# A change to a kernel

A Trainium2 kernel in Tile. Each change is traced through the code before it is run; then its result is given, and at the end why.

## The inputs

From the reference program:

~~~python
D_MODEL = 1024
BATCH = 1
SEQ = 512
DEPTH = 2
CTX_LEN = 256
GRID_W = 64
HEAD_DIM = 64
MIX_DIM = D_MODEL
NORM_EPS = 1e-6
RWKV_HEADS = D_MODEL // 4 // HEAD_DIM
RWKV_DIM = RWKV_HEADS * HEAD_DIM
RWKV_W_LORA = 64
RWKV_A_LORA = 64
RWKV_G_LORA = 128
RWKV_COLS = 3 * RWKV_DIM + 2 * RWKV_W_LORA + 2 * RWKV_A_LORA + RWKV_G_LORA
RWKV_GN_EPS = 64e-5
MLA_HEADS = D_MODEL // 2 // HEAD_DIM
MLA_NOPE = 64
MLA_ROPE = 32
MLA_V = HEAD_DIM
MLA_QK = MLA_NOPE + MLA_ROPE
MLA_Q_RANK = D_MODEL // 2
MLA_KV_RANK = D_MODEL // 4
MLA_DIM = MLA_HEADS * MLA_V
MLA_COLS = MLA_Q_RANK + MLA_KV_RANK + MLA_ROPE
Q_BLOCK = 128
ROPE_BASE = 10000.0
MLSTM_HEADS = D_MODEL // 4 // HEAD_DIM
MLSTM_QK = HEAD_DIM // 2
MLSTM_V = HEAD_DIM
MLSTM_DIM = MLSTM_HEADS * MLSTM_V
MLSTM_CHUNK = 64
GATE_SOFTCAP = 15.0
MLSTM_COLS = 2 * MLSTM_HEADS * MLSTM_QK + 2 * MLSTM_DIM + 4 * MLSTM_HEADS
IN_COLS = RWKV_COLS + MLA_COLS + MLSTM_COLS
FFN_HIDDEN = -(-8 * D_MODEL // (3 * 256)) * 256
~~~

The reference program's inputs, by name, type and shape:

~~~text
x: float32 [1, 512, 1024]
c: float32 [1, 1024]
ctx: float32 [1, 256, 1024]
c_ctx: float32 [1024]
mod_w: float32 [2, 1024, 6144]
mod_b: float32 [2, 6144]
norm1_g: float32 [2, 1024]
norm2_g: float32 [2, 1024]
w_in: float32 [2, 1024, 2736]
w_out: float32 [2, 1024, 1024]
ffn_w_in: float32 [2, 1024, 5632]
ffn_w_out: float32 [2, 2816, 1024]
rwkv_mu: float32 [2, 1152]
rwkv_w0: float32 [2, 2, 256]
rwkv_w2: float32 [2, 2, 64, 256]
rwkv_a0: float32 [2, 2, 256]
rwkv_a2: float32 [2, 2, 64, 256]
rwkv_g2: float32 [2, 128, 256]
rwkv_k_k: float32 [2, 256]
rwkv_k_a: float32 [2, 256]
rwkv_r_k: float32 [2, 4, 64]
rwkv_ln_g: float32 [2, 256]
rwkv_ln_b: float32 [2, 256]
mla_q_norm_g: float32 [2, 512]
mla_w_uq: float32 [2, 512, 768]
mla_kv_norm_g: float32 [2, 256]
mla_w_ukv: float32 [2, 256, 1024]
mla_q_qknorm_g: float32 [2, 96]
mla_k_qknorm_g: float32 [2, 96]
mlstm_conv_w: float32 [2, 3, 256]
mlstm_conv_b: float32 [2, 256]
mlstm_i_b: float32 [2, 2, 4]
mlstm_f_b: float32 [2, 2, 4]
mlstm_norm_g: float32 [2, 256]
~~~

## The kernel

This version passes the check below. Parts that the changes do not touch are left out, as marked.

~~~python
import math
from contextlib import ExitStack
import numpy as np
import concourse.bass as bass
import concourse.tile as tile
from concourse import mybir
from concourse._compat import with_exitstack
F32 = mybir.dt.float32
F32R = mybir.dt.float32r
I32 = mybir.dt.int32
AF = mybir.ActivationFunctionType
ALU = mybir.AluOpType
AX = mybir.AxisListType
PSUM = bass.MemoryType.PSUM
DRAM = bass.MemoryType.DRAM
P = 128
D = 1024
KD = D // P
TL, TC = 512, 256
T = TL + TC
NT = T // P
DEPTH = 2
FH = 2816
KF = FH // P
PARTS = (8, 7, 7)
EPS = 1e-6
GN_EPS = 64e-5
CDEC = 0.5 * math.exp(-0.5)
QK_SCALE = 96.0 ** -0.5
MAGIC = float(0x5F3759DF)
N_IN = 22
COLS = {}
# ... lines 33 to 38 left out
N_COL = _n
MOD_PE = [m for k in range(KD) for m in (k, KD + k)]
MOD_DVE = [(0, m) for m in range(16, 48)] + [(1, m) for m in range(48)]
def constants():
# ... lines 43 to 58 left out
    c["c_maskn"] = np.tile(-0.5 * (s > t), (2, 1)).astype(f)
    lev = [(s // l == t // l) & (s % l < l // 2) & (t % l >= l // 2) for l in (32, 64)]
    c["c_lev"] = np.tile(np.stack(lev, 1), (2, 1, 1)).astype(f)
    c["c_id16"] = np.tile(np.eye(16, dtype=f)[None], (P, 1, 1))
# ... lines 63 to 65 left out
    c["c_r64"] = np.tile((np.arange(256) % 64 != 0).astype(f), (P, 1))
# ... lines 67 to 76 left out
def pack(inp):
# ... lines 78 to 80 left out
    def cm(w, width=P):
        *b, K, M = w.shape
        w = w.reshape(*b, K // P, P, M // width, width)
        n = len(b)
        return np.ascontiguousarray(w.transpose(*range(n), n + 2, n + 1, n, n + 3))
    def km(w):
        *b, K, M = w.shape
        n = len(b)
        return np.ascontiguousarray(w.reshape(*b, K // P, P, M).transpose(*range(n), n + 1, n, n + 2))
    o["xT"] = km(np.concatenate([a["x"][0], a["ctx"][0]], 0).T)
    o["cT"] = km(np.stack([a["c"][0], a["c_ctx"]], 1))
    mw = a["mod_w"]
    o["mod_p"] = cm(mw[0])[MOD_PE]
    o["mod_d"] = np.stack([np.ascontiguousarray(mw[l, :, m * P:m * P + P].T) for l, m in MOD_DVE])
    o["cB"] = np.broadcast_to(np.stack([a["c"][0], a["c_ctx"]], 0), (P, 2, D)).copy()
# ... lines 96 to 101 left out
    def heads(v, axis):
        s = v.shape
        v = v.reshape(*s[:axis], 2, 2, 64, *s[axis + 1:])
        return np.swapaxes(v, axis, axis + 1).reshape(s)
    wo = a["w_out"]
    o["w_out"] = cm(np.concatenate([heads(wo[:, :256], 1), wo[:, 256:]], 1))
    fi = cm(a["ffn_w_in"])
    o["ffn_in"] = np.ascontiguousarray(np.stack([fi[:, :KF], fi[:, KF:]], 2))
# ... lines 110 to 113 left out
    o["w2"] = a["rwkv_w2"].reshape(DEPTH, P, 256)
    o["a2"] = a["rwkv_a2"].reshape(DEPTH, P, 256)
    o["g2"] = np.ascontiguousarray(heads(a["rwkv_g2"], 2))
    col = lambda v: v.reshape(DEPTH, -1, P).transpose(0, 2, 1)
    vec = {"g1": a["norm1_g"], "g2": a["norm2_g"], "mu": a["rwkv_mu"], "w0": a["rwkv_w0"], "a0": a["rwkv_a0"],
           "kk": a["rwkv_k_k"], "ka": a["rwkv_k_a"], "rk": a["rwkv_r_k"], "lng": heads(a["rwkv_ln_g"], 1),
           "lnb": heads(a["rwkv_ln_b"], 1), "qn": a["mla_q_norm_g"], "kvn": a["mla_kv_norm_g"], "cw": a["mlstm_conv_w"],
           "cb": a["mlstm_conv_b"], "mn": a["mlstm_norm_g"]}
    o["cols"] = np.ascontiguousarray(np.concatenate([col(vec[n]) for n in COLS], 2).transpose(1, 0, 2))
    o["mod_b"] = np.ascontiguousarray(col(a["mod_b"]).transpose(1, 0, 2))
# ... lines 124 to 133 left out
def trunk(ctx, tc, I, out, dbg=None):
    nc = tc.nc
    pe, ve, ac, gp, sp = nc.tensor, nc.vector, nc.scalar, nc.gpsimd, nc.sync
    cst = ctx.enter_context(tc.tile_pool(name="cst", bufs=1))
    wp = ctx.enter_context(tc.tile_pool(name="wp", bufs=2))
    hp = ctx.enter_context(tc.tile_pool(name="hp", bufs=8))
    sm = ctx.enter_context(tc.tile_pool(name="sm", bufs=2))
    dr = ctx.enter_context(tc.tile_pool(name="dr", bufs=1, space=DRAM))
    def dump(name, ap):
        if dbg is not None and name in dbg:
            gp.dma_start(out=dbg[name], in_=ap)
    def const(name, pool=None):
        t = (pool or cst).tile(list(I[name].shape), F32, name=name, tag=name, bufs=1)
        sp.dma_start(out=t, in_=I[name])
        return t
    cT = const("cT")
# ... lines 150 to 153 left out
    ident, flip = idj[:, 0], idj[:, 1]
    ones1, hsel = sel[:, 0:1], sel[:, 1:3]
    rows = const("rows")
    kbs = const("c_kb")
# ... lines 158 to 164 left out
    one128 = cst.tile([P, P], F32, name="one128")
    gp.memset(one128, 1.0)
    idr = cst.tile([P, P], F32R, name="idr")
    ac.activation(idr, ident, AF.Copy)
    def col(l, name, j=0, n=1):
        a = COLS[name][0] + j
        return cols[:, l, a:a + n]
    def rsqrt(dst, src, w, tag):
        t = sm.tile([P, 24], F32, name="nwt" + tag, bufs=1)[:, :w]
        ve.tensor_scalar(dst.bitcast(I32), src.bitcast(I32), 1, None, ALU.logical_shift_right)
        ve.tensor_scalar(dst.bitcast(I32), dst.bitcast(I32), -1.0, MAGIC, ALU.mult, ALU.add)
        for _ in range(3):
            ve.tensor_tensor(t, dst, dst, ALU.mult)
            ve.scalar_tensor_tensor(t, t, -0.5, src, ALU.mult, ALU.mult)
            ve.scalar_tensor_tensor(dst, t, 1.5, dst, ALU.add, ALU.mult)
    def split(hi, lo, src):
        ac.activation(hi, src, AF.Copy)
        return ve.tensor_tensor(lo, src, hi.bitcast(F32), ALU.subtract)
    def weight(src, k, m):
        raw = wp.tile([P, 1024], F32, name="wr", bufs=2)[:, :k * m].rearrange("p (k m) -> p k m", m=m)
        hi = wp.tile([P, 1024], F32R, name="wh", bufs=2)[:, :k * m].rearrange("p (k m) -> p k m", m=m)
        lo = wp.tile([P, 1024], F32R, name="wl", bufs=2)[:, :k * m].rearrange("p (k m) -> p k m", m=m)
        sp.dma_start(out=raw, in_=src)
        split(hi, lo, raw)
        return hi, lo
    def pages(n, order=None):
        t = {k: hp.tile([P, 2, T], F32R, name="hpage") for k in order or range(n)}
        return [(t[k][:, 0], t[k][:, 1]) for k in range(n)]
    def mm3(o, a, b, start, stop):
        pe.matmul(o, a[0], b[0], start=start, stop=False)
        pe.matmul(o, a[0], b[1], start=False, stop=False)
        pe.matmul(o, a[1], b[0], start=False, stop=stop)
    KORD = (0, 1, 6, 7, 2, 3, 4, 5)
    def spans(nt):
        return ((0, TL), (TL, nt)) if nt > TL else ((0, nt),)
    def gemm(pool, parts, act, ranges, order=None):
        kl = [(h, lo, j, k0 + j) for h, lo, k0 in parts for j in order or range(h.shape[1])]
        for a, b in ranges:
            ps = pool.tile([P, 512], F32, name="gm")[:, :b - a]
            for i, (h, lo, j, k) in enumerate(kl):
                for n, (x, y) in enumerate(((h, 0), (h, 1), (lo, 0))):
                    pe.matmul(ps, x[:, j], act[k][y][:, a:b], start=(i == 0 and n == 0),
                              stop=(i == len(kl) - 1 and n == 2))
            yield ps, a, b
    sc = cst.tile([P, KD, 2], F32, name="sc")
    ac.activation(sc, cT, AF.Tanh, scale=0.5)
    ve.scalar_tensor_tensor(sc, sc, 1.0, cT, ALU.add, ALU.mult)
    ve.tensor_scalar(sc, sc, 0.5, None, ALU.mult)
    mods = [cst.tile([P, 48, 2], F32, name=f"mod{l}") for l in range(DEPTH)]
    gains = [cst.tile([P, 2, KD, 2], F32, name=f"gain{l}") for l in range(DEPTH)]
    def mod_pe(k, wk, bufs, pool):
        ps = pool.tile([P, 512], F32, name="mps")[:, :4].rearrange("p (m s) -> p m s", s=2)
        for i in range(2):
            w = wk.tile([P, KD, P], F32, name="wm", bufs=bufs)
            sp.dma_start(out=w, in_=I["mod_p"][2 * k + i])
            for j in range(KD):
                pe.matmul(ps[:, i], w[:, j], sc[:, j], start=(j == 0), stop=(j == KD - 1))
        m = slice(k, k + KD + 1, KD)
        ve.tensor_tensor(mods[0][:, m], ps, modb[:, 0, m].unsqueeze(2).to_broadcast([P, 2, 2]), ALU.add)
        gain(0, 0, k, k + 1)
    def silu_rows(wk):
        cb = wk.tile([P, 2, D], F32, name="cB", bufs=1)
        t = wk.tile([P, 2, D], F32, name="cT2", bufs=1)
        sp.dma_start(out=cb, in_=I["cB"])
        ac.activation(t, cb, AF.Tanh, scale=0.5)
        for s in range(2):
            ve.scalar_tensor_tensor(cb[:, s], t[:, s], 1.0, cb[:, s], ALU.add, ALU.mult)
        return cb, t
    def mod_dve(l, m, cb, t, wk, bufs):
        w = wk.tile([P, D], F32, name="wm", bufs=bufs)
        sp.dma_start(out=w, in_=I["mod_d"][MOD_DVE.index((l, m))])
        for s in ((1, 0) if l == 0 or m < 16 else (0,)):
            ve.tensor_tensor_reduce(out=t[:, s], in0=w, in1=cb[:, s], scale=0.5, scalar=modb[:, l, m:m + 1],
                                    op0=ALU.mult, op1=ALU.add, accum_out=mods[l][:, m, s:s + 1])
    def gain(l, which, a=0, b=KD):
        n = 1 if l == DEPTH - 1 and which == 1 else 2
        s = mods[l][:, 24 * which + 8 + a:24 * which + 8 + b, :n]
        g = col(l, ("g1", "g2")[which], a, b - a).unsqueeze(2).to_broadcast([P, b - a, n])
        ve.scalar_tensor_tensor(gains[l][:, which, a:b, :n], s, 1.0, g, ALU.add, ALU.mult)
    def norm_stat(ss, X, k, a, b, tmp):
        sq = tmp.tile([P, 512], F32, name="sq")[:, :b - a]
        ac.activation(sq, X[:, k, a:b], AF.Square)
        w = (b - a) // P
        for n in range(w):
            pe.matmul(ss[:, n:n + 1], sq[:, n * P:(n + 1) * P], ones1, start=(k == 0 and n == 0),
                      stop=(k == KD - 1 and n == w - 1))
    def norm_apply(l, which, X, h, ss, a, b, tmp, pm):
        s, w = int(a >= TL), (b - a) // P
        rs = sm.tile([P, 8], F32, name="rs")[:, :w]
        ms = sm.tile([P, 8], F32, name="ms")[:, :w]
        ve.tensor_scalar(ms, ss[:, :w], 1.0 / D, EPS, ALU.mult, ALU.add)
        rsqrt(rs, ms, w, "n")
        bc = pm.tile([P, 512], F32, name="psm")[:, :b - a]
        for n in range(w):
            pe.matmul(bc[:, n * P:(n + 1) * P], rs[:, n:n + 1].to_broadcast([P, P]), ident, start=True, stop=True)
        for k in range(KD):
            u = tmp.tile([P, 512], F32, name="hu", bufs=3)[:, :b - a]
            ve.tensor_tensor(u, X[:, k, a:b], bc, ALU.mult)
            ac.activation(u, u, AF.Identity, bias=mods[l][:, 24 * which + k, s:s + 1],
                          scale=gains[l][:, which, k, s:s + 1])
            split(h[k][0][:, a:b], h[k][1][:, a:b], u)
    def stat_banks(pm, n):
        return [pm.tile([P, 512], F32, name=f"ss{i}", bufs=1) for i in range(n)]
    zs = [dr.tile([N_IN - 8, P, T], F32, name=f"zs{l}") for l in range(DEPTH)]
    ktd = dr.tile([8, 96, T], F32, name="ktd")
    qtd = dr.tile([8, 96, T], F32, name="qtd")
    xs = dr.tile([P, KD, TL], F32, name="xs")
    def in_weight(l, m):
        return [(*weight(I["w_in"][l, m], KD, P), 0)]
    def pads(z):
        for i in (0, 513, 770):
            gp.memset(z[:, i:i + 1], 0.0)
    def shift(t, z, u, c, n):
        e = 769 if n > TL else 512
        ve.tensor_tensor(u[:, :e], z[:, 0:e], z[:, 2:e + 2], ALU.add)
        for a, b in ((0, TL), (TL, n)):
            if b > a:
                o = a + (a > 0)
                i = ve.scalar_tensor_tensor(t[:, a:b], u[:, o:o + b - a], c, t[:, a:b], ALU.mult, ALU.add)
        return i
    ORDER = ((4, 5, 0, 1, 2, 3), (5, 4, 3, 2, 1, 0))
    WK = [(p, j, slice(64 * j, 64 * j + 64), slice(64 - 64 * j, 128 - 64 * j)) for p in range(2) for j in range(2)]
    def joint(a0, a1):
        return bass.AP(tensor=a0.tensor, offset=a0.offset,
                       ap=[list(a0.ap[0]), [a1.offset - a0.offset, 2]] + [list(x) for x in a0.ap[1:]])
    def rwkv_in(l, ctx_out, h, rp, rq, tp, pm, pc, each):
        nt = T if ctx_out else TL
        der = rp.tile([P, 24], F32, name="der")
        mu = col(l, "mu", 0, 9)
# ... lines 294 to 297 left out
        vt, yt = (rp.tile([P, 2, T], F32, name=n) for n in ("vt", "yt"))
        rr, kx, kk = (rq.tile([P, 2, T], F32, name=n) for n in ("rr", "kx", "kk"))
        wa = [q.tile([P, T], F32, name="wa") for q in (rp, rq)]
        vx = tp.tile([P, 2, T], F32, name="vx", bufs=1)
        dst = [rr[:, 0], rr[:, 1], kx[:, 0], kx[:, 1], vx[:, 0], vx[:, 1], *wa]
        for m in (2, 3, 6, 7, 4, 5, 0, 1):
            n = nt if m in (0, 1) else T
            z = tp.tile([P, 772], F32, name="zp")
            pads(z)
            t = dst[m]
            for ps, a, b in gemm(pc, in_weight(l, m), h, spans(n)):
                o = 1 if a == 0 else 2
                ac.activation(z[:, a + o:b + o], ps, AF.Copy)
                ac.activation(t[:, a:b], ps, AF.Copy, scale=der[:, m:m + 1])
            u = tp.tile([P, 772], F32, name="zu")
# ... lines 313 to 316 left out
        ssk = pm.tile([P, 512], F32, name="psm")[:, :24].rearrange("p (n h) -> p n h", h=4)
        for p in range(2):
            sq = tp.tile([P, 772], F32, name="zu")
            ac.activation(sq[:, :T], kx[:, p], AF.Square, scale=col(l, "kk", p))
            for n in range(NT):
                pe.matmul(ssk[:, n, 2 * p:2 * p + 2], sq[:, n * P:(n + 1) * P], hsel, start=True, stop=True)
        ks = rp.tile([P, 24], F32, name="ks")
        kr = rp.tile([P, 24], F32, name="kr")
        ve.tensor_scalar(ks, ssk.rearrange("p n h -> p (n h)"), 1e-24, None, ALU.max)
        rsqrt(kr, ks, 24, "r")
        krr = tp.tile([P, 772], F32, name="zu")[:4, :T]
        for a, b in ((0, 4), (4, 6)):
            pk = pm.tile([P, 512], F32, name="psm")
# ... lines 330 to 332 left out
        for p in range(2):
            for a, b in ((0, 512), (512, T)):
                bc = pm.tile([P, 512], F32, name="psm")[:, :b - a]
                pe.matmul(bc, hrow[:, p], krr[:, a:b], start=True, stop=True)
                ve.scalar_tensor_tensor(kk[:, p, a:b], kx[:, p, a:b], col(l, "kk", p), bc, ALU.mult, ALU.mult)
        vt = vt[:, :, :].rearrange("p a (n b) -> p (a n) b", b=256)
        for n in range(NT):
            ps = pm.tile([P, 512], F32, name="psm")
# ... lines 341 to 344 left out
        bs = rp.tile([P, NT, 4], F32, name="bs")
        psb = pm.tile([P, 512], F32, name="psm")[:, :24].rearrange("p (n h) -> p n h", h=4)
        for p in range(2):
            rk = tp.tile([P, 772], F32, name="zu")
            ve.scalar_tensor_tensor(rk[:, :nt], rr[:, p, :nt], col(l, "rk", p), kx[:, p, :nt], ALU.mult, ALU.mult)
            for n in range(nn):
                pe.matmul(psb[:, n, 2 * p:2 * p + 2], rk[:, n * P:(n + 1) * P], hsel, start=True, stop=True)
        ve.tensor_copy(bs[:, :nn], psb[:, :nn])
        yt = yt[:, :, :].rearrange("p a (c b) -> p (a c) b", b=P)
        return rr, kx, kk, vt, yt, wa, bs, der
    def rwkv_scan(l, ctx_out, data, wk, pm, pc):
        rr, kx, kk, vt, yt, wa, bs, der = data
        hw = wk.tile([P, 8], F32, name="hw", bufs=1)
        ve.tensor_scalar(hw, cols[:, l, COLS["w0"][0]:COLS["a0"][1]], 0.5, None, ALU.mult)
        lora = wk.tile([P, 2, 256], F32, name="lora", bufs=1)
        for i, n in enumerate(("w2", "a2")):
            sp.dma_start(out=lora[:, i], in_=I[n][l])
        seen = set()
        S = wk.tile([P, 2, 2, 64], F32, name="st")
        gp.memset(S, 0.0)
        flat = lambda ap: ap.rearrange("p a b -> p (a b)")
        el = lambda: wk.tile([P, 2, 2, P], F32, name="el", bufs=4)
        q64 = lambda n, **k: wk.tile([P, 2, 2, 2, 64], F32, name=n, **k)
        f8 = lambda t: t[:, :, :, :, :].rearrange("p d a c b -> p (d a c) b")
        flat8 = lambda t: t[:, :, :, :, :].rearrange("p d a c b -> p (d a c b)")
        ps512 = lambda: pm.tile([P, 512], F32, name="psm")
        v8 = lambda t: t.rearrange("p (q b) -> p q b", b=64)
        b8 = lambda m: m.unsqueeze(1).to_broadcast([P, 8, 64])
        def prep(nd, has_y):
            tok = [slice(n * P, (n + 1) * P) for n in nd]
            both = lambda t: joint(t[:, :, tok[0]], t[:, :, tok[1]])
            def lowrank(i):
                t = el()
                ps = [ps512()[:, :256].rearrange("p (a t) -> p a t", a=2) for d in range(2)]
                for p in range(2):
                    for d in range(2):
                        hr = slice(64 * d, 64 * d + 64)
                        pe.matmul(ps[d][:, p], lora[hr, i, p * P:(p + 1) * P], wa[i][hr, tok[d]], start=True, stop=True)
                for d in range(2):
                    for p in range(2):
                        c = 4 * i + 2 * d + p
                        ac.activation(t[:, d, p], ps[d][:, p], AF.Tanh, scale=0.5, bias=hw[:, c:c + 1])
                return t
            th = lowrank(0)
            gp.tensor_scalar(th, th, 1.0, None, ALU.add)
            ta = lowrank(1)
            cs = el()
# ... lines 392 to 394 left out
            ex = wk.tile([P, 2, 2, 2, 65], F32, name="ex", bufs=1)
            gp.memset(joint(ex[:, 0, :, :, 0], ex[:, 1, :, :, 64]), 1.0)
            winc = joint(ex[:, 0, :, :, 1:65], ex[:, 1, :, :, 0:64])
            wexc = joint(ex[:, 0, :, :, 0:64], ex[:, 1, :, :, 1:65])
# ... lines 399 to 401 left out
            wl = wk.tile([P, 2, 2, 2], F32, name="wl", bufs=2)
# ... lines 403 to 413 left out
            pr = wk.tile([P, 2, 2, 2, 2, 64], F32, name="pr")
            kb = wk.tile([P, 2, 2, 2, 2, 64], F32, name="kb", bufs=1)
# ... lines 416 to 435 left out
            U = q64("ntr")
            ve.tensor_tensor(f8(U), pnv, b8(maskn), ALU.mult)
            nq = 2 if has_y else 1
            av = wk.tile([P, 2, 2, 2, 2, 64], F32, name="av", bufs=1)
            ar = wk.tile([P, 2, 2, 2, 2, 64], F32, name="ar")
# ... lines 441 to 454 left out
            kt = wk.tile([P, 2, 2, 2, 2, 64], F32, name="kt")
# ... lines 456 to 463 left out
            vu = wk.tile([P, 2, 2, 2, 2, 64], F32, name="vu")
# ... lines 465 to 476 left out
            tb = lambda: wk.tile([P, 16, 2, 16], F32, name="tb")
# ... lines 478 to 481 left out
            N = wk.tile([P, 16, 16], F32, name="nb", bufs=1)
            X = wk.tile([P, 16, 16], F32, name="xb", bufs=1)
# ... lines 484 to 488 left out
            tm = wk.tile([P, 512], F32, name="iz", bufs=1)
# ... lines 490 to 495 left out
            W = wk.tile([P, 8, 8], F32, name="wb", bufs=1)
# ... lines 497 to 502 left out
            MT, M = q64("imt"), q64("im")
# ... lines 504 to 508 left out
            def each(x, y):
                o = pm.tile([P, 512], F32, name="inv")
                for q, (d, p, c) in enumerate(dpc):
                    a, b = (x, y) if not isinstance(x, tuple) else (x[d], y[d])
                    for j in range(2):
                        hr = slice(64 * j, 64 * j + 64)
                        pe.matmul(v8(o)[hr, q], a[hr, d, p, c], b[hr, d, p, c], start=True, stop=True)
                return o
            pz = each(U, M)
            Z = q64("iz", bufs=1)
# ... lines 519 to 524 left out
            Z = q64("iz", bufs=1)
# ... lines 526 to 532 left out
        def scan(nd, has_y, pr, ar, kt, vu, x1, mf, wl):
# ... lines 534 to 537 left out
            for e in range(2):
                cd = (e, 1 - e)
                pA = pc.tile([P, 2, 2, 2, 64], F32, name="pA")
                pB = pc.tile([P, 2, 2, 2, 64], F32, name="pB")
                for d, p, j, hr in dpj:
                    pe.matmul(pA[hr, 0, d, p], pr[hr, d, p, cd[d], 0], S[hr, d, p], start=True, stop=True)
                xsb = wk.tile([P, 2, 2, 64], F32, name="xsb", bufs=1)
# ... lines 545 to 552 left out
                S2 = wk.tile([P, 2, 2, 64], F32, name="st")
# ... lines 554 to 567 left out
                S = S2
# ... lines 569 to 572 left out
    def rwkv_post(l, ctx_out, data, y, wk, pm):
        rr, kx, kk, vt, yt, wa, bs, der = data
        nn = (T if ctx_out else TL) // P
        g2 = wk.tile([P, 256], F32, name="g2", bufs=1)
        sp.dma_start(out=g2, in_=I["g2"][l])
        n_ = nn * P
        z = wk.tile([P, 772], F32, name="gz", bufs=1)
        pads(z)
        sp.dma_start(out=z[:, 1:513], in_=zs[l][0, :, 0:512])
# ... lines 582 to 587 left out
        u = wk.tile([P, 772], F32, name="gu", bufs=1)
# ... lines 589 to 592 left out
        half = lambda: wk.tile([P, 256], F32, name="ph", bufs=3)
        st = wk.tile([P, 3, NT, 4], F32, name="pst", bufs=1)
# ... lines 595 to 606 left out
        for n in range(nn):
# ... lines 608 to 614 left out
            py = pm.tile([P, 512], F32, name="psm")
            pgt = pm.tile([P, 512], F32, name="psm")
# ... lines 617 to 629 left out
    LAT_ONLY = (8, 9, 10, 11, 12, 16, 20, 21)
    def in_rest(l, ctx_out, h, krt, wk, pool):
        for m in (15, 13, 14, 9, 10, 11, 12, 16, 17, 18, 19, 20, 21, 8):
            n = TL if (not ctx_out and m in LAT_ONLY) else T
            for ps, a, b in gemm(pool, in_weight(l, m), h, spans(n)):
                z = wk.tile([P, 512], F32, name="ze", bufs=1)[:, :b - a]
# ... lines 636 to 639 left out
                pt = pool.tile([P, 512], F32, name="gm")[:, :(b - a) // P * 48].rearrange("p (n c) -> p n c", c=48)
# ... lines 641 to 643 left out
    def page(wk, l, m, n, tag, **kw):
        t = wk.tile([P, 772], F32, name=tag, **kw)[:, :n]
        sp.dma_start(out=t, in_=zs[l][m - 8, :, :n])
        return t
    def mla_up(l, ctx_out, wk, pm, krt):
        nq = T if ctx_out else TL
        qkg, rope = const("qkg", wk), const("c_rope", wk)
        def latent(tiles, gname, n, tag):
            ss = pm.tile([P, 512], F32, name="ss", bufs=1)[:, :8]
            nn, K = n // P, len(tiles)
            parts = pages(K)
            for j, m in enumerate(tiles):
                z = page(wk, l, m, n, "lz")
                sq = wk.tile([P, 772], F32, name="lz")[:, :n]
# ... lines 658 to 665 left out
            ms = wk.tile([P, 8], F32, name="ms")[:, :nn]
            rs = wk.tile([P, 8], F32, name=f"rs{tag}", bufs=1)[:, :nn]
# ... lines 668 to 670 left out
        def up(act, wt, n, M):
            ps = pm.tile([P, 512], F32, name="up")[:, :M]
            for k in range(len(act)):
                mm3(ps, [x[:, n * P:(n + 1) * P] for x in act[k]], wt[k], k == 0, k == len(act) - 1)
            return ps
        def up_weight(name, K, a, b):
            wt = []
            for k in range(0, K, 2):
                hi, lo = weight(I[name][l, :, k:k + 2, a:b], 2, b - a)
                wt += [(hi[:, i], lo[:, i]) for i in range(2)]
            return wt
        rt = wk.tile([P, 2, 4, 64], F32, name="rt", bufs=1)
# ... lines 683 to 688 left out
        def rotate(dst, src, i, n, H):
            if n >= 4:
                ve.tensor_tensor(dst, src, rows[:, l, 32 * i:32 * i + 32].unsqueeze(1).to_broadcast([P, H, 32]),
                                 ALU.mult)
                return
            b = wk.tile([P, 4, 32], F32, name="rb")
            for a in range(2):
                ve.tensor_tensor(b[:, :H, 16 * a:16 * a + 16], src[:, :, 16 - 16 * a:32 - 16 * a],
                                 rt[:, i, n, 32 + 16 * a:48 + 16 * a].unsqueeze(1).to_broadcast([P, H, 16]), ALU.mult)
            ve.tensor_tensor(dst, src, rt[:, i, n, 0:32].unsqueeze(1).to_broadcast([P, H, 32]), ALU.mult)
            ve.tensor_tensor(dst, dst, b[:, :H], ALU.add)
        def by_channel(src, H, dst, n, h0):
            for a in range(0, H, 4):
                ps = pm.tile([P, 512], F32, name="bc")
                for h in range(4):
                    pe.transpose(ps[:96, h * P:(h + 1) * P], src[:, a + h], ident)
                t = wk.tile([96, 4, P], F32, name="stg", bufs=3)
                ac.activation(t, ps[:96, :512].rearrange("p (h b) -> p h b", b=P), AF.Copy)
                sp.dma_start(out=dst[h0 + a:h0 + a + 4, :, n * P:(n + 1) * P].rearrange("h c t -> c h t"), in_=t)
        kn_ = lambda: wk.tile([P, 8, 96], F32, name="kn", bufs=4)
        sq_ = lambda: wk.tile([P, 512], F32, name="ksq")
        ckv, rkv = latent((13, 14), "kvn", T, "kv")
        kr2 = wk.tile([P, NT, 32], F32, name="kr2", bufs=1)
        ks = wk.tile([P, NT], F32, name="ks1", bufs=1)
        sq = sq_()[:, :NT * 32].rearrange("p (n c) -> p n c", c=32)
# ... lines 714 to 719 left out
        for n in range(NT):
            ps = up(ckv, wt, n, 512)
            st = wk.tile([P, 2, 8], F32, name="qst")
# ... lines 723 to 733 left out
        V = [[hp.tile([P, 2, T], F32R, name="hpage")[:, :, :].rearrange("p a (n b) -> p (a n) b", b=256)
# ... lines 735 to 743 left out
        cq, rq = latent((9, 10, 11, 12), "qn", nq, "q")
        for a in range(2):
            wt = up_weight("uq", 4, 384 * a, 384 * a + 384)
            for n in range(nq // P):
                ps = up(cq, wt, n, 384)
                st = wk.tile([P, 2, 8], F32, name="qst")
# ... lines 750 to 757 left out
                qr = wk.tile([P, 4, 32], F32, name="qr")
# ... lines 759 to 762 left out
    def mla_attend(l, ctx_out, y, V, wk, pm):
        nq = T if ctx_out else TL
        psum = lambda: pm.tile([P, 512], F32, name="mx")
        qkg = const("qkg", wk)
        def load(h):
            r = []
            for src, i, n in ((ktd, 1, T), (qtd, 0, nq)):
                t = wk.tile([96, T], F32, name="kq", bufs=2)[:, :n]
                sp.dma_start(out=t, in_=src[h, :, :n])
                hi, lo = (wk.tile([97, T], F32R, name=f"k{i}{j}")[:, :n] for j in range(2))
# ... lines 773 to 779 left out
        def maxima(kq, q0, q1, k0):
            kh, kl, qh, ql = kq
            mx = wk.tile([P, 4, 2], F32, name="mx")
            mr = wk.tile([P, 4], F32R, name="mr")
# ... lines 784 to 797 left out
        def attend(h, kq, q0, q1, k0):
            kh, kl, qh, ql = kq
            w, qs = (q1 - q0) * P, slice(q0 * P, q1 * P)
            po = pm.tile([P, 512], F32, name="po", bufs=1)
            acc = wk.tile([P, 512], F32, name="acc")
            kts = range(k0 // P, NT)
            for kt in kts:
                ks = slice(kt * P, (kt + 1) * P)
                ps = pm.tile([P, 512], F32, name="st")[:, :w]
# ... lines 807 to 809 left out
                e = acc if kt == kts[0] else wk.tile([P, 512], F32, name="pe", bufs=3)
                ac.activation(e[:, :w], ps, AF.Exp, scale=QK_SCALE)
                th = wk.tile([P, 512], F32R, name="pth")
                tl = wk.tile([P, 512], F32R, name="ptl")
# ... lines 814 to 823 left out
            r = wk.tile([P, 512], F32, name="rden", bufs=1)
# ... lines 825 to 832 left out
        def run(g):
            if g is not None:
                next(g, None)
# ... lines 836 to 851 left out
    def gates(l, krt, Q, wk, pool):
        psum = lambda: pool.tile([P, 512], F32, name="gm")
        room = [wk.tile([P, 512], F32, name="el", bufs=4) for _ in range(3)]
        used = [0, 0, 0]
        def small(i, *s):
            n = math.prod(s)
            t = room[i][:, used[i]:used[i] + n]
            used[i] += n
            if len(s) == 1:
                return t
            names = "abcd"[:len(s)]
            return t.rearrange(f"p ({' '.join(names)}) -> p {' '.join(names)}", **dict(zip(names, s)))
        cap = small(0, NT, 16)
        ve.tensor_tensor(cap, krt[:, :, 32:48], rows[:, l, 64:80].unsqueeze(1).to_broadcast([P, NT, 16]), ALU.add)
        ac.activation(cap, cap, AF.Tanh, scale=1.0 / 15)
        c5 = cap.rearrange("p n (d g h) -> p n g d h", d=2, g=2)
        G = small(0, NT, 2, 8)
# ... lines 869 to 873 left out
        ac.activation(l4, l4, AF.Ln, bias=1.0)
# ... lines 875 to 877 left out
        st = small(0, 2, NT, 8)
# ... lines 879 to 885 left out
        R = NT * 8
# ... lines 887 to 895 left out
        row = sm.tile([1, 3 * R], F32, name="grow", bufs=1)
# ... lines 897 to 903 left out
        mi = sm.tile([P, 1], F32, name="gmi", bufs=1)[:R]
# ... lines 905 to 922 left out
    def mlstm(l, ctx_out, y, wk, pm, Q):
        nt = T if ctx_out else TL
        tri, qsel = const("c_tri", wk), const("c_qsel", wk)
        cwh = wk.tile([P, 8], F32, name="cwh", bufs=1)
        qk = []
        for j in range(2):
            n = nt if j == 0 else T
            z = wk.tile([P, 772], F32, name="mz", bufs=3)
# ... lines 931 to 936 left out
            t = wk.tile([P, 772], F32, name="mz", bufs=3)
            ac.activation(t[:, :e], z[:, 1:1 + e], AF.Identity, scale=col(l, "cw", 2 + j), bias=col(l, "cb", j))
            ve.scalar_tensor_tensor(t[:, :e], z[:, 0:e], col(l, "cw", j), t[:, :e], ALU.mult, ALU.add)
            ve.scalar_tensor_tensor(t[:, :e], z[:, 2:2 + e], col(l, "cw", 4 + j), t[:, :e], ALU.mult, ALU.add)
# ... lines 941 to 945 left out
            o = wk.tile([P, T], F32, name=f"mqk{j}", bufs=1)
# ... lines 947 to 952 left out
        kt = wk.tile([P, NT, P], F32, name="mkt", bufs=1)
        va = wk.tile([P, NT, 4, 65], F32, name="mva", bufs=1)
        gp.memset(va[:, :, :, 64:65], 1.0)
        vz = [page(wk, l, 18 + j, T, "mz", bufs=3) for j in range(2)]
        for n in range(NT):
            ps = pm.tile([P, 512], F32, name="psm")
# ... lines 959 to 963 left out
        hs = wk.tile([P, NT, 256], F32, name="hs", bufs=1)
        seen = set()
        C = []
        for d in range(2):
            c = wk.tile([P, 4, 65], F32, name=f"C{d}", bufs=1)
            gp.memset(c, 0.0)
            C.append(c)
        def chunk(d, i, n):
            has_y = ctx_out or n < 4
            tok = slice(n * P, (n + 1) * P)
            c4 = slice(4 * d, 4 * d + 4)
            pbn = pm.tile([P, 512], F32, name="psm")
            pb = pbn[:, :P]
            sb = wk.tile([P, 4, 32], F32, name="sb", bufs=1)
            gp.tensor_copy(sb, Q[:, 2, i, c4].unsqueeze(2).to_broadcast([P, 4, 32]))
            pe.matmul(pb, sb[:, :, :].rearrange("p h b -> p (h b)"), ident, start=True, stop=True)
            end = P - 1 if d == 0 else 0
            so = wk.tile([P, 1], F32, name="so")
            ve.tensor_copy(so, pb[:, end:end + 1])
            if has_y:
                qd = wk.tile([P, P], F32, name="qd")
                ve.tensor_tensor(qd, q[:, tok], pb, ALU.mult)
                pss = pm.tile([P, 512], F32, name="psm")
                pbg = pm.tile([P, 512], F32, name="psm")
                qz = wk.tile([P, 4, P], F32, name="m4", bufs=3)
                gp.tensor_tensor(qz, q[:, tok].unsqueeze(1).to_broadcast([P, 4, P]),
                                 qsel[:, :].unsqueeze(2).to_broadcast([P, 4, P]), ALU.mult)
                pe.matmul(pss, k[:, tok], qz[:, :, :].rearrange("p h t -> p (h t)"), start=True, stop=True)
                for h in range(4):
                    cl = slice(h * P, (h + 1) * P)
                    pe.matmul(pbg[:, cl], Q[:, 0, i, 4 * d + h:4 * d + h + 1].to_broadcast([P, P]), ident,
                              start=True, stop=True)
                s = wk.tile([P, 4, P], F32, name="m4", bufs=3)
                ve.tensor_tensor(s, pss.rearrange("p (h t) -> p h t", t=P),
                                 tri[:, d].unsqueeze(1).to_broadcast([P, 4, P]), ALU.mult)
                x = wk.tile([P, 4, P], F32, name="m4", bufs=3)
# ... lines 1000 to 1005 left out
                pe.matmul(pn.rearrange("p h b -> p (h b)"), qd, C[d][:, :, :].rearrange("p h b -> p (h b)"),
                          start=True, stop=False)
                for h in range(4):
                    pe.matmul(pn[:, h], x[:, h], va[:, n, h], start=False, stop=(h == 3))
                r = wk.tile([P, 4, 1], F32, name="mr")
# ... lines 1011 to 1015 left out
                if n in seen:
                    t = wk.tile([P, 4, 64], F32, name="m1")
                    ve.tensor_tensor(t, pn[:, :, 0:64], rb, ALU.mult)
                    gp.tensor_tensor(hv, hv, t, ALU.add)
                else:
                    seen.add(n)
# ... lines 1022 to 1024 left out
            kd = wk.tile([P, 4, 32], F32, name="kd4", bufs=1)
            gp.tensor_tensor(kd, kt[:, n].rearrange("p (h b) -> p h b", b=32),
                             Q[:, 3, i, c4].unsqueeze(2).to_broadcast([P, 4, 32]), ALU.mult)
            pc = pm.tile([P, 512], F32, name="psm")[:, :260].rearrange("p (h b) -> p h b", b=65)
            pe.matmul(pc.rearrange("p h b -> p (h b)"), kd[:, :, :].rearrange("p h b -> p (h b)"),
                      va[:, n].rearrange("p h b -> p (h b)"), start=True, stop=True)
            cl = wk.tile([P, 4, 65], F32, name="cl", bufs=1)
            ve.tensor_tensor(cl, pc, qsel[:, :].unsqueeze(2).to_broadcast([P, 4, 65]), ALU.mult)
# ... lines 1033 to 1037 left out
        st = wk.tile([P, 2, 24], F32, name="mst", bufs=1)
        ng = wk.tile([P, 2], F32, name="ng", bufs=1)
# ... lines 1040 to 1046 left out
        for n in range(nn):
            sq = wk.tile([P, 256], F32, name="m1")
            ac.activation(sq, hs[:, n], AF.Square)
            ve.tensor_reduce(st[:, 0, 4 * n:4 * n + 4], sq[:, :].rearrange("p (h b) -> p h b", b=64), AX.X, ALU.add)
        w = 4 * nn
        ve.tensor_scalar(st[:, 0, :w], st[:, 0, :w], 1.0 / 64, EPS, ALU.mult, ALU.add)
        rsqrt(st[:, 1, :w], st[:, 0, :w], w, "m")
        for n in range(nn):
            hv = hs[:, n].rearrange("p (h b) -> p h b", b=64)
            ve.tensor_tensor(hv, hv, st[:, 1, 4 * n:4 * n + 4].unsqueeze(2).to_broadcast([P, 4, 64]), ALU.mult)
            ps = pm.tile([P, 512], F32, name="psm")
# ... lines 1058 to 1060 left out
            for j in range(2):
                ve.tensor_tensor(y[:, 6 + j, tok], ps[:, j * P:(j + 1) * P], so[j][:, tok], ALU.mult)
    def residual(l, which, X, m, ps, a, b):
        s = int(a >= TL)
        return ve.scalar_tensor_tensor(X[:, m, a:b], ps, mods[l][:, 24 * which + 16 + m, s:s + 1], X[:, m, a:b],
                                       ALU.mult, ALU.add)
    def xload(pool, l):
        X = pool.tile([P, KD, T], F32, name="X", bufs=1)
        if l == 0:
            for k in range(KD):
                sp.dma_start(out=X[:, k], in_=I["xT"][:, k])
        else:
            for k in range(KD):
                sp.dma_start(out=X[:, k, :TL], in_=xs[:, k])
        return X
    def pool(name, bufs=2, side="left", space=None):
        kw = {"space": space} if space is not None else {"side": side}
        return tc.tile_pool(name=name, bufs=bufs, **kw)
    early = ExitStack()
    xm = early.enter_context(pool("xm"))
    with pool("x0") as xp, pool("p0", 2, space=PSUM) as pm:
        X = xload(xp, 0)
        h = pages(KD)
        ss = stat_banks(pm, 2)
        for k in range(KD):
            for r, (a, b) in enumerate(spans(T)):
                norm_stat(ss[r], X, k, a, b, xp)
        for k in range(KD):
            mod_pe(k, xp, 8, pm)
        for r, (a, b) in enumerate(spans(T)):
            norm_apply(0, 0, X, h, ss[r], a, b, xp, pm)
    cb, t = silu_rows(xm)
    todo = [(0, m) for m in range(16, 48)] + [(1, m) for m in range(48)]
    def mod_some(n, wk, bufs, ins):
        with tc.issue_after(ins.ins):
            for _ in range(min(n, len(todo))):
                mod_dve(*todo.pop(0), cb, t, wk, bufs)
    for l in range(DEPTH):
        ctx_out = l < DEPTH - 1
        nt = T if ctx_out else TL
        krt = sm.tile([P, NT, 48], F32, name="krt", bufs=1)
        Q = sm.tile([P, 5, NT, 8], F32, name="Q", bufs=1)
        rstack, mstack = ExitStack(), ExitStack()
        rp = rstack.enter_context(pool(f"rp{l}", 1, "right"))
        with pool(f"pm{l}", 2, space=PSUM) as pm, pool(f"pc{l}", 1, space=PSUM) as pc, \
                pool(f"pt{l}", 2, space=PSUM) as pgm, pool(f"rq{l}", 1, "right") as rq:
            with pool(f"tp{l}") as tp:
                data = rwkv_in(l, ctx_out, h, rp, rq, tp, pm, pgm, lambda i: mod_some(3 if l == 0 else 0, xm, 4, i))
            early.close()
            with pool(f"rg{l}") as wk:
                rwkv_scan(l, ctx_out, data, wk, pm, pc)
                in_rest(l, ctx_out, h, krt, wk, pgm)
                gates(l, krt, Q, wk, pgm)
        y = mstack.enter_context(pool(f"y{l}", 1)).tile([P, KD, T], F32, name="y")
        with ExitStack() as st:
            psb = st.enter_context(pool(f"pb{l}", 3, space=PSUM))
            wm = st.enter_context(pool(f"ml{l}"))
            with pool(f"po{l}", 2, "right") as wk:
                rwkv_post(l, ctx_out, data, y, wk, psb)
            rstack.close()
            mlstm(l, ctx_out, y, wm, psb, Q)
            with pool(f"mu{l}") as wk, pool(f"pu{l}", 2, space=PSUM) as pm:
                V = mla_up(l, ctx_out, wk, pm, krt)
            with pool(f"ma{l}") as wk, pool(f"pa{l}", 2, space=PSUM) as pm:
                mla_attend(l, ctx_out, y, V, wk, pm)
        dump(f"y{l}", y[:, :, :nt])
        with ExitStack() as st:
            X = xload(st.enter_context(pool(f"x{l + 1}", 1, "right")), l)
            tmp = st.enter_context(pool(f"ft{l}", 2, "right"))
            pgm = st.enter_context(pool(f"pf{l}", 4, space=PSUM))
            pm = st.enter_context(pool(f"ps{l}", 2, space=PSUM))
            if l == 0:
                cb, t = silu_rows(tmp)
            yh = pages(KD, KORD)
            for k in KORD:
                split(yh[k][0][:, :nt], yh[k][1][:, :nt], y[:, k, :nt])
            mstack.close()
            fp = st.enter_context(pool(f"f{l}", 2, "right"))
            def add(which, get, act, order, each, after=None):
                if after is not None:
                    rng = spans(nt) if nt > TL else ((0, 256), (256, 512))
                    ss = stat_banks(pm, 2)
                    last = KD - 2
                else:
                    last = KD
                for m in range(last):
                    for ps, a, b in gemm(pgm, get(m), act, spans(nt), order):
                        i = residual(l, which, X, m, ps, a, b)
                        if after is not None:
                            for r, (a2, b2) in enumerate(rng):
                                if a <= a2 < b:
                                    norm_stat(ss[r], X, m, a2, b2, tmp)
                    each(m, i)
                if after is None:
                    return
                tail = [(m, get(m)) for m in range(last, KD)]
                gain(*after)
                hn = None
                for r, (a, b) in enumerate(rng):
                    for m, w in tail:
                        for ps, _, _ in gemm(pgm, w, act, ((a, b),), order):
                            residual(l, which, X, m, ps, a, b)
                            norm_stat(ss[r], X, m, a, b, tmp)
                    if hn is None:
                        hn = pages(KD)
                    norm_apply(*after, X, hn, ss[r], a, b, tmp, pm)
                return hn
            h = add(0, lambda m: [(*weight(I["w_out"][l, m], KD, P), 0)], yh, KORD, lambda m, i: None, (l, 1))
            dump(f"xm{l}", X[:, :, :nt])
            k0 = 0
            for part, size in enumerate(PARTS):
                hid = []
                for j in range(k0, k0 + size):
                    wg = [(*weight(I["ffn_in"][l, j, 0], KD, P), 0)]
                    wu = [(*weight(I["ffn_in"][l, j, 1], KD, P), 0)]
                    hh = fp.tile([P, 2, T], F32R, name="hid", bufs=PARTS[0])
                    for (pgt, a, b), (pup, _, _) in zip(gemm(pgm, wg, h, spans(nt)), gemm(pgm, wu, h, spans(nt))):
                        t2 = fp.tile([P, 512], F32, name="ft")[:, :b - a]
                        ac.activation(t2, pgt, AF.Tanh, scale=0.5)
                        ve.scalar_tensor_tensor(t2, t2, 1.0, pgt, ALU.add, ALU.mult)
                        ve.scalar_tensor_tensor(t2, t2, 0.5, pup, ALU.mult, ALU.mult)
                        hl = split(hh[:, 0, a:b], hh[:, 1, a:b], t2)
                    hid.append((hh[:, 0], hh[:, 1]))
                    mod_some(2, tmp, 3, hl)
                def done(m, ins):
                    if l == DEPTH - 1 and part == len(PARTS) - 1:
                        sp.dma_start(out=out[:, m], in_=X[:, m, :TL])
                    elif part < 2:
                        mod_some(1, tmp, 3, ins)
                last = part == len(PARTS) - 1 and l + 1 < DEPTH
                if last:
                    mod_some(len(todo), tmp, 3, hl)
                h2 = add(1, lambda m: [(*weight(I["ffn_out"][l, m, :, k0:k0 + size], size, P), 0)], hid, None, done,
                         (l + 1, 0) if last else None)
                k0 += size
            h = h2
            dump(f"x{l}", X[:, :, :nt])
            if l + 1 < DEPTH:
                for k in range(KD):
                    sp.dma_start(out=xs[:, k], in_=X[:, k, :TL])
def kernel(**inputs):
    import concourse.bacc as bacc
# ... lines 1203 to 1205 left out
    ins = {n: nc.dram_tensor(f"in_{n}", a.shape, mybir.dt.from_np(a.dtype), kind="ExternalInput").ap()
           for n, a in arrays.items()}
    out = nc.dram_tensor("out_0", (P, KD, TL), F32, kind="ExternalOutput").ap()
    with tile.TileContext(nc, schedule_with_timeline_sim=True) as tc:
        trunk(tc, ins, out)
    r = run_bass_kernel_spmd(nc, [{f"in_{n}": a for n, a in arrays.items()}], core_ids=[0])
    o = r.results[0]["out_0"]
    return np.ascontiguousarray(o.transpose(1, 0, 2).reshape(D, TL).T).reshape(1, TL, D)
~~~

## The check

Each version is built for the chip and then run in the instruction-level simulator with its race detector on. The run must end, and the outputs must be finite and agree with the reference within bounds. A version can fail by a data race, a semaphore race, a deadlock, NaN or inf, wrong values, a read of memory that it has not written, or a refusal by the build. The simulator fills memory that was never written with NaN and refuses most reads of bytes that still belong to an earlier tile. Tile gives a tile its slot at its first write; tiles of one tag take their slots in the order in which the code first writes them, while other ready work may be reordered; a deadlock over slots is found when the kernel is built.

## Change 1, to the kernel above

~~~diff
--- before.py
+++ after.py
@@ -1105,7 +1105,7 @@
         with pool(f"pm{l}", 2, space=PSUM) as pm, pool(f"pc{l}", 1, space=PSUM) as pc, \
                 pool(f"pt{l}", 2, space=PSUM) as pgm, pool(f"rq{l}", 1, "right") as rq:
             with pool(f"tp{l}") as tp:
-                data = rwkv_in(l, ctx_out, h, rp, rq, tp, pm, pgm, lambda i: mod_some(3 if l == 0 else 0, xm, 4, i))
+                data = rwkv_in(l, ctx_out, h, rp, rq, tp, pm, pgm, lambda i: mod_some(2 if l == 0 else 0, xm, 4, i))
             early.close()
             with pool(f"rg{l}") as wk:
                 rwkv_scan(l, ctx_out, data, wk, pm, pc)
@@ -1165,7 +1165,7 @@
                         hn = pages(KD)
                     norm_apply(*after, X, hn, ss[r], a, b, tmp, pm)
                 return hn
-            h = add(0, lambda m: [(*weight(I["w_out"][l, m], KD, P), 0)], yh, KORD, lambda m, i: None, (l, 1))
+            h = add(0, lambda m: [(*weight(I["w_out"][l, m], KD, P), 0)], yh, KORD, lambda m, i: mod_some(1 if l == 0 else 0, tmp, 3, i), (l, 1))
             dump(f"xm{l}", X[:, :, :nt])
             k0 = 0
             for part, size in enumerate(PARTS):
~~~

### Trace

1. The diff, in order.
   - Hunk 1: during `rwkv_in` at l = 0, each callback runs `mod_some` with 2 instead of 3. It touches `todo`, the `xm` tag `wm` (4 slots of [128, 1024] F32), `cb`, `t` and columns of `mods[0]`.
   - Hunk 2: the `each` of `add(0, ...)` was empty. At l = 0 it now pops one `todo` entry, using the `tmp` tag `wm` (3 slots), the `tmp` copies of `cb` and `t`, and `mods`. At l = 1 it pops none.

2. The `todo` list is `[(0, m) for m in range(16, 48)] + [(1, m) for m in range(48)]`, 80 entries popped from the front. Columns 0..15 of `mods[0]` come from `mod_pe`, through `slice(k, k + KD + 1, KD)`. Each other column is written only by `mod_dve`, through `accum_out=mods[l][:, m, s:s + 1]`.

3. How many callbacks does `rwkv_in` make? Its loop is `for m in (2, 3, 6, 7, 4, 5, 0, 1)`, 8 trips, and the call to `each` is in left-out lines. With one call a trip the old code popped 3 × 8 = 24 entries, columns 16..39. That reaches exactly the end of what `gain(0, 1)` reads, so the old constant fits one call a trip. The new count is 2 × 8 = 16: trip 1 writes 16 and 17, trip 5 writes 24 and 25, trip 8 writes 30 and 31. The next entry is (0, 32).

4. Does the attention residual still have its gate? `residual(0, 0, ...)` reads column `24 * which + 16 + m`, that is 16..23 for m = 0..7. They were written in trips 1 to 4. Closed.

5. Which `cb` and `t` does the new callback use? `early.close()` releases `xm`, but `if l == 0: cb, t = silu_rows(tmp)` rebinds the trunk variables before `add(0, ...)`. `mod_some` looks them up when called, so it reads the live tiles. The `wm` tile is [P, D] with 3 buffers, the same tag and shape as the later ffn calls use, so the pool's maximum is unchanged.

6. Is the anchor valid? `i = residual(...)` is the returned Vector instruction, and `mod_some` takes `ins.ins`, as `done` does through the same path. At l = 1 the count is 0, so the loop body creates nothing. The added instruction is a Vector op with SBUF inputs `w` and `cb` and SBUF outputs. Both inputs span all partitions from 0, so the start-quadrant mismatch in the Trainium skill's "VectorE: DVE Perf Modes" does not arise.

7. How often does the new callback run before the next consumer? `after` is `(l, 1)`, hence `last = KD - 2` = 6, and `for m in range(last)` ends each trip with `each(m, i)`. Calls:
   - m = 0 pops (0, 32).
   - m = 3 pops (0, 35).
   - m = 5 pops (0, 37).

   The tail, m = 6 and 7, goes through `for m, w in tail` and contains no call of `each`. Six pops, not eight; the next entry is (0, 38).

8. What does `gain(*after)` read? With l = 0, which = 1, a = 0, b = 8 it takes `mods[l][:, 24 * which + 8 + a:24 * which + 8 + b, :n]`, columns 32..39, with n = 2. Columns 38 and 39 have had no writer. Can another path have filled them? `mod_pe` ends at column 15, and `mods` is a `cst` tile with no memset in the printed lines. Tile's dependencies follow traced order, so a write traced later cannot be a producer for this read.

9. When are 38 and 39 written? The first `mod_some(2, tmp, 3, hl)` in the ffn loop pops (0, 38) and (0, 39), after `add` has returned. They do not repair `gains[0][:, 1, 6:8]`. `norm_apply(0, 1, ...)` uses those gains as `scale` for k = 6 and 7, so any NaN from unwritten bytes enters both `h` pages and the ffn.

10. Remaining columns: shifts 24..31 were written in `rwkv_in`. Ffn gates 40..47 are popped at j = 1..4 of the first part, before `add(1, ...)`. Layer 1's columns are popped in the ffn calls and in `done`, all before `gain(1, 0)`; `mod_some(len(todo), ...)` then finds `todo` empty. No further shortfall appears.

11. Weighing: the order of pops is fixed by the Python trace, so the missing columns are the same on every schedule. The first faulty event is the scalar_tensor_tensor in `gain(0, 1)` reading two never-written columns of `mods[0]`. NaN in `h` and the output is its consequence. No race or slot cycle precedes it in the printed lines. The forecast is a read of unwritten memory, with NaN as the alternative label.

Verdict before the run: it reads memory that it has not written, or goes out of bounds (chance of passing: 3 in 100).

### Result

The version read memory that it had not written, or went out of bounds.

~~~text
RuntimeError: Attempt to read data for sbuf tensor mod0_105 (id: 23) accessed memory that's partially uninitialized
~~~

## Trying a fix

Steps 7 to 9 found this fault. The message's mod0_105 is `mods[0]`; "partially uninitialized" fits its unwritten columns 38 and 39, though no column is printed. Before `gain(0, 1)` two more pops are needed; giving them to callbacks m = 4 and 5 keeps both moves of the change.

~~~diff
--- before.py
+++ after.py
@@ -1166,5 +1166,6 @@
                     norm_apply(*after, X, hn, ss[r], a, b, tmp, pm)
                 return hn
-            h = add(0, lambda m: [(*weight(I["w_out"][l, m], KD, P), 0)], yh, KORD, lambda m, i: mod_some(1 if l == 0 else 0, tmp, 3, i), (l, 1))
+            h = add(0, lambda m: [(*weight(I["w_out"][l, m], KD, P), 0)], yh, KORD,
+                    lambda m, i: mod_some(1 + (m > 3) if l == 0 else 0, tmp, 3, i), (l, 1))
             dump(f"xm{l}", X[:, :, :nt])
             k0 = 0
~~~

The six callbacks now pop 1, 1, 1, 1, 2 and 2 entries, eight in all. After the 16 in `rwkv_in` that writes columns 32 to 39 before `gain(0, 1)`, and the ffn resumes at (0, 40), as before the change. The tag `wm` keeps its shape and three slots, so the space total stays. The remaining risk is a slot or queue cycle made by the two added pops; each anchor precedes its pops, so it seems small. Chance of passing: 93 in 100.

The patched version passed the check.

The run confirms that eight pops in `add` after those of `rwkv_in` write all that `gain(0, 1)` reads; the patched version was not run on a chip. It cures the fault and keeps both moves, giving up only the even rate of one pop per callback. The forecast's 16 pops in `rwkv_in` rest on left-out calls of `each`. A `mod_some(2, tmp, 3, i)` just before `gain(*after)`, for layer 0's second norm only, would be another place.

## Why change 1 failed

The deciding rule is the check's refusal of unwritten memory, applied to the code's pop order: `todo` is emptied from the front, so a column is ready for a `gain` only if enough pops are traced before it. Before the change `rwkv_in` alone popped the 24 entries up to column 39, and `add(0, ...)` owed none.

A chip would be harmed too (not run): by the code, the gains for k = 6 and 7 would be computed from stale bytes.

The trace in hindsight. Step 7 decided it, counting six callbacks because the tail has none, with step 8 matching that to the eight columns read.

Step 3 rested on left-out lines: one `each` call per `rwkv_in` trip was inferred from the 24 entries that the passing kernel needs. The runs support it. With N calls, the failing version popped 2N + 6 entries, too few, and the patched version 2N + 8, enough; the need is 24, so N = 8. The first result settles that the missing writes are met as an unwritten read, before any NaN reaches an output. Step 11's exact instruction stays likely, since the message names only the tensor.

To carry over. When queued writes are spread over callbacks at a different rate, count the callbacks that really run before each consumer, leaving out tail iterations that skip the callback, and compare the total with the range the consumer reads.
